# Sliding-window attention scores: the key remainder held in both partition halves so that the correction product contracts over all 128 partitions

A Trainium2 kernel in Tile, reviewed for correctness before it was run.

## The reference

~~~python
import jax, jax.numpy as jnp
from jax import lax
import numpy as np
D_MODEL = 1024
BATCH = 1
SEQ = 1024
DEPTH = 1
HEAD_DIM = 64
D_MIX = D_MODEL
A_WIDTH = D_MIX // 4
A_HEADS = A_WIDTH // HEAD_DIM
B_WIDTH = D_MIX // 2
B_HEADS = B_WIDTH // HEAD_DIM
B_KV_HEADS = B_HEADS // 4
B_GROUP = B_HEADS // B_KV_HEADS
WINDOW = 128
C_WIDTH = D_MIX // 4
C_HEADS = C_WIDTH // HEAD_DIM
CHUNK = 64
D_FF = (11 * D_MODEL) // 4
CONV_WIDTH = 3
PLE_DIM = 256
ROPE_THETA = 10000.0
EPS = 1e-6
PART_SIZES = [A_WIDTH, A_WIDTH, A_WIDTH, A_WIDTH,
              B_WIDTH, B_KV_HEADS * HEAD_DIM, B_KV_HEADS * HEAD_DIM,
              C_WIDTH, C_WIDTH, C_WIDTH, C_WIDTH]
D_IN = int(sum(PART_SIZES))
SPLITS = [int(v) for v in np.cumsum(PART_SIZES)[:-1]]
kernel_name = "hybrid_hgrn2_swa_retention_trunk"
def _rmsnorm(x, gain=None):
    x32 = x.astype(jnp.float32)
    y = x32 * lax.rsqrt(jnp.mean(x32 * x32, axis=-1, keepdims=True) + EPS)
    if gain is not None:
        y = y * gain.astype(jnp.float32)
    return y
def _rope_tables(positions):
    inv = 1.0 / (ROPE_THETA ** (jnp.arange(0, HEAD_DIM, 2, dtype=jnp.float32) / HEAD_DIM))
    ang = positions.astype(jnp.float32)[..., None] * inv
    ang = jnp.concatenate([ang, ang], axis=-1)
    return jnp.cos(ang)[:, :, None, :], jnp.sin(ang)[:, :, None, :]
def _apply_rope(x, cos, sin):
    x = x.astype(jnp.float32)
    x1, x2 = jnp.split(x, 2, axis=-1)
    return x * cos + jnp.concatenate([-x2, x1], axis=-1) * sin
def _chunk(t):
    b, s, h, d = t.shape
    return t.reshape(b, s // CHUNK, CHUNK, h, d).transpose(0, 3, 1, 2, 4)
def _unchunk(t):
    b, h, n, c, d = t.shape
    return t.transpose(0, 2, 3, 1, 4).reshape(b, n * c, h, d)
def _hgrn2(q, f_logit, inp, g, lb, gnorm_gain):
    b, s, h, d = q.shape
    lb = lb.astype(jnp.float32).reshape(h, d)
    fl = f_logit.astype(jnp.float32)
    log_f = jnp.log(lb + (1.0 - lb) * jax.nn.sigmoid(fl))
    k = (1.0 - lb) * jax.nn.sigmoid(-fl)
    to_n = lambda t: jnp.moveaxis(_chunk(t.astype(jnp.float32)), 2, 0)
    qc, kc, vc, lfc = to_n(q), to_n(k), to_n(inp), to_n(log_f)
    mask3 = jnp.tril(jnp.ones((CHUNK, CHUNK), dtype=bool))[None, None, :, :, None]
    def step(state, xs):
        qn, kn, vn, lfn = xs
        bcum = jnp.cumsum(lfn, axis=2)
        diff = bcum[:, :, :, None, :] - bcum[:, :, None, :, :]
        dec = jnp.where(mask3, jnp.exp(jnp.where(mask3, diff, 0.0)), 0.0)
        scores = jnp.einsum('bhtk,bhsk,bhtsk->bhts', qn, kn, dec)
        o = jnp.einsum('bhts,bhsv->bhtv', scores, vn) \
            + jnp.einsum('bhtk,bhkv->bhtv', qn * jnp.exp(bcum), state)
        b_last = bcum[:, :, -1:, :]
        state = jnp.exp(b_last)[:, :, 0, :, None] * state \
            + jnp.einsum('bhsk,bhsv->bhkv', kn * jnp.exp(b_last - bcum), vn)
        return state, o
    s0 = jnp.zeros((b, h, d, inp.shape[-1]), jnp.float32)
    _, o = lax.scan(step, s0, (qc, kc, vc, lfc))
    o = _unchunk(jnp.moveaxis(o, 0, 2))
    o = _rmsnorm(o, gnorm_gain.reshape(h, -1)) * jax.nn.silu(g.astype(jnp.float32))
    return o.reshape(b, s, -1)
def _swa_sinks(q, k, v, sinks, cos, sin):
    b, s, hq, d = q.shape
    nb = s // WINDOW
    q = _apply_rope(q, cos, sin)
    k = _apply_rope(k, cos, sin)
    v = v.astype(jnp.float32)
    qb = q.reshape(b, nb, WINDOW, B_KV_HEADS, B_GROUP, d)
    def band(t):
        tp = jnp.pad(t, ((0, 0), (WINDOW, 0), (0, 0), (0, 0))).reshape(b, nb + 1, WINDOW, B_KV_HEADS, d)
        return jnp.concatenate([tp[:, :-1], tp[:, 1:]], axis=2)
    kb, vb = band(k), band(v)
    scores = jnp.einsum('bnqhgd,bnkhd->bnhgqk', qb, kb) * (d ** -0.5)
    qi = jnp.arange(WINDOW)[:, None]
    kj = jnp.arange(2 * WINDOW)[None, :]
    rel = qi + WINDOW - kj
    key_abs = jnp.arange(nb)[:, None, None] * WINDOW + kj[None] - WINDOW
    valid = ((rel >= 0) & (rel < WINDOW))[None] & (key_abs >= 0)
    scores = jnp.where(valid[None, :, None, None], scores, -jnp.inf)
    sink = jnp.broadcast_to(sinks.astype(jnp.float32).reshape(1, 1, B_KV_HEADS, B_GROUP, 1, 1),
                            scores.shape[:-1] + (1,))
    probs = jax.nn.softmax(jnp.concatenate([scores, sink], axis=-1), axis=-1)[..., :2 * WINDOW]
    o = jnp.einsum('bnhgqk,bnkhd->bnqhgd', probs, vb)
    return o.reshape(b, s, hq * d)
def _retention(q, k, v, g, cos, sin):
    b, s, h, d = q.shape
    q = _apply_rope(q, cos, sin)
    k = _apply_rope(k, cos, sin) * (d ** -0.5)
    qc, kc, vc = _chunk(q), _chunk(k), _chunk(v.astype(jnp.float32))
    log_g = jnp.log(1.0 - 2.0 ** (-5.0 - jnp.arange(h, dtype=jnp.float32)))
    idx = jnp.arange(CHUNK, dtype=jnp.float32)
    rel = idx[:, None] - idx[None, :]
    causal = rel >= 0
    dmat = jnp.where(causal[None], jnp.exp(jnp.where(causal[None], rel[None], 0.0) * log_g[:, None, None]), 0.0)
    intra = jnp.einsum('bhnid,bhnjd->bhnij', qc, kc) * dmat[None, :, None]
    o = jnp.einsum('bhnij,bhnjv->bhniv', intra, vc)
    k_dec = jnp.exp((CHUNK - 1.0 - idx)[None, :] * log_g[:, None])
    contrib = jnp.einsum('bhnjd,bhnjv->nbhdv', kc * k_dec[None, :, None, :, None], vc)
    chunk_decay = jnp.exp(CHUNK * log_g)[None, :, None, None]
    def step(state, u):
        return chunk_decay * state + u, state
    s0 = jnp.zeros((b, h, d, vc.shape[-1]), jnp.float32)
    _, s_before = lax.scan(step, s0, contrib)
    q_dec = jnp.exp((idx + 1.0)[None, :] * log_g[:, None])
    o = o + jnp.einsum('bhnid,nbhdv->bhniv', qc * q_dec[None, :, None, :, None], s_before)
    o = _unchunk(o)
    o = _rmsnorm(o) * jax.nn.silu(g.astype(jnp.float32))
    return o.reshape(b, s, -1)
def _conv_ffn(h, w_gate, w_up, conv_w, conv_b, w_down):
    gate = h @ w_gate
    gate = lax.conv_general_dilated(gate, conv_w[:, None, :].astype(gate.dtype), window_strides=(1,),
                                    padding=[(CONV_WIDTH - 1, 0)],
                                    dimension_numbers=('NWC', 'WIO', 'NWC'),
                                    feature_group_count=D_FF) + conv_b
    return (jax.nn.gelu(gate) * (h @ w_up)) @ w_down
def setup_inputs(seed: int = 0) -> dict:
    key = jax.random.key(seed)
    ks = jax.random.split(key, 20)
    nrm = lambda k, shape, scale: jax.random.normal(k, shape, jnp.float32) * scale
    x = nrm(ks[0], (BATCH, SEQ, D_MODEL), 1.0)
    p = nrm(ks[1], (DEPTH, BATCH, SEQ, PLE_DIM), 1.0)
    offset = jax.random.randint(ks[2], (BATCH, 1), 0, 4096, dtype=jnp.int32)
    positions = (offset + jnp.arange(SEQ, dtype=jnp.int32)[None, :]).astype(jnp.int32)
    return {
        "x": x,
        "p": p,
        "positions": positions,
        "attn_norm": 1.0 + nrm(ks[3], (DEPTH, D_MODEL), 0.02),
        "w_in": nrm(ks[4], (DEPTH, D_MODEL, D_IN), D_MODEL ** -0.5),
        "hgrn_lb": nrm(ks[5], (DEPTH, A_WIDTH), 0.5),
        "hgrn_gnorm": 1.0 + nrm(ks[6], (DEPTH, A_WIDTH), 0.02),
        "attn_sinks": nrm(ks[7], (DEPTH, B_HEADS), 1.0),
        "w_out": nrm(ks[8], (DEPTH, D_MIX, D_MODEL), 0.5 * D_MIX ** -0.5),
        "ffn_norm": 1.0 + nrm(ks[9], (DEPTH, D_MODEL), 0.02),
        "w_gate": nrm(ks[10], (DEPTH, D_MODEL, D_FF), D_MODEL ** -0.5),
        "w_up": nrm(ks[11], (DEPTH, D_MODEL, D_FF), D_MODEL ** -0.5),
        "conv_w": nrm(ks[12], (DEPTH, CONV_WIDTH, D_FF), CONV_WIDTH ** -0.5),
        "conv_b": nrm(ks[13], (DEPTH, D_FF), 0.02),
        "w_down": nrm(ks[14], (DEPTH, D_FF, D_MODEL), 0.5 * D_FF ** -0.5),
        "ple_norm": 1.0 + nrm(ks[15], (DEPTH, D_MODEL), 0.02),
        "w_ple_gate": nrm(ks[16], (DEPTH, D_MODEL, D_MODEL), D_MODEL ** -0.5),
        "w_ple_proj": nrm(ks[17], (DEPTH, PLE_DIM, D_MODEL), 0.5 * PLE_DIM ** -0.5),
        "final_norm": 1.0 + nrm(ks[18], (D_MODEL,), 0.02),
    }
def reference(x, p, positions, attn_norm, w_in, hgrn_lb, hgrn_gnorm, attn_sinks, w_out,
              ffn_norm, w_gate, w_up, conv_w, conv_b, w_down, ple_norm, w_ple_gate, w_ple_proj,
              final_norm):
    b, s, _ = x.shape
    dt = x.dtype
    cos, sin = _rope_tables(positions)
    lb_all = jnp.cumsum(jax.nn.softmax(hgrn_lb.astype(jnp.float32), axis=0), axis=0)
    lb_all = lb_all - lb_all[0:1]
    r = x
    for i in range(DEPTH):
        h = _rmsnorm(r, attn_norm[i]).astype(dt)
        z = h @ w_in[i]
        aq, af, ai, ag, bq, bk, bv, cq, ck, cv, cg = jnp.split(z, SPLITS, axis=-1)
        hd = lambda t: t.reshape(b, s, -1, HEAD_DIM)
        ya = _hgrn2(hd(aq), hd(af), hd(ai), hd(ag), lb_all[i], hgrn_gnorm[i])
        yb = _swa_sinks(hd(bq), hd(bk), hd(bv), attn_sinks[i], cos, sin)
        yc = _retention(hd(cq), hd(ck), hd(cv), hd(cg), cos, sin)
        mix = jnp.concatenate([ya, yb, yc], axis=-1).astype(dt)
        r = r + mix @ w_out[i]
        h2 = _rmsnorm(r, ffn_norm[i]).astype(dt)
        r = r + _conv_ffn(h2, w_gate[i], w_up[i], conv_w[i], conv_b[i], w_down[i])
        gate = jax.nn.sigmoid(_rmsnorm(r, ple_norm[i]).astype(dt) @ w_ple_gate[i])
        r = r + (p[i] @ w_ple_proj[i]) * gate
    return _rmsnorm(r, final_norm).astype(dt)
_drawn_inputs = setup_inputs
def setup_inputs(seed=0):
    import zlib
    import numpy as np
    out = dict(_drawn_inputs(seed))
    spreads = {}
    factors = {'attn_norm': 6.364,
     'hgrn_gnorm': 8.0,
     'attn_sinks': 200.0,
     'ffn_norm': 6.621,
     'conv_b': 21.901,
     'ple_norm': 200.0,
     'final_norm': 24.334,
     'p': 3.026,
     'w_ple_gate': 4.531,
     'w_ple_proj': 3.029}
    for name, (base, spread) in spreads.items():
        noise = np.random.default_rng([zlib.crc32(name.encode()), seed]).standard_normal(out[name].shape)
        drawn = base * np.exp(spread * noise) if base else spread * noise
        out[name] = __import__('jax').numpy.asarray(drawn.astype(out[name].dtype))
    for name, factor in factors.items():
        out[name] = (out[name] * factor).astype(out[name].dtype)
    return out
~~~

## The kernel before

This version passed the check below.

Parts that the change does not touch are left out, as marked.

~~~python
import functools
from contextlib import ExitStack
import numpy as np
import concourse.bass as bass
import concourse.tile as tile
from concourse import mybir
from concourse._compat import with_exitstack
F32 = mybir.dt.float32
F32R = mybir.dt.float32r
I32 = mybir.dt.int32
U8 = mybir.dt.uint8
AF = mybir.ActivationFunctionType
ALU = mybir.AluOpType
AX = mybir.AxisListType
PSUM = bass.MemoryType.PSUM
P = 128
T = 1024
D = 1024
KD = D // P
NC = T // P
NF = 22
EPS = 1e-6
H2 = 512
LEVELS = (1, 2, 4, 8, 16, 32, 64)
PIECES = ((0, 512), (512, 768), (768, 1024))
GROUPS = (5, 5, 5, 4, 3)
FT = ["af0", "aq0", "ai0", "af1", "aq1", "ai1", "ag0", "ck0", "cq0", "cv0", "ag1", "ck1", "cq1", "cv1",
      "bk", "bv", "bq0", "bq1", "bq2", "bq3", "cg0", "cg1"]
NS = 3
C_G1, C_G2, C_G3, C_G4 = 0, 8, 16, 24
C_CW, C_CB, C_GN, C_LB = 32, 32 + 66, 32 + 88, 32 + 90
N_SM = 32 + 92
TWO_PI = 2.0 * np.pi
# ... lines 34 to 42 left out
PI_PARTS = _parts()
MAGIC = float(1.5 * 2**23)
PI_IN = float(np.nextafter(np.float32(np.pi), np.float32(0)))
DBG = []
@with_exitstack
def trunk(ctx: ExitStack, tc: tile.TileContext, a, out, dbg):
    nc = tc.nc
    V, S, G, TE = nc.vector, nc.scalar, nc.gpsimd, nc.tensor
    cp = ctx.enter_context(tc.tile_pool(name="const", bufs=1))
    big = ctx.enter_context(tc.tile_pool(name="big", bufs=16))
    wp = ctx.enter_context(tc.tile_pool(name="wp", bufs=2))
    ps = ctx.enter_context(tc.tile_pool(name="ps", bufs=1, space=PSUM))
# ... lines 55 to 57 left out
    def pg(name):
        return ps.tile([P, H2], F32, tag="g", bufs=3, name=name)
    def b1(name):
        return ps.tile([P, H2], F32, tag="b1", bufs=5, name=name)
    def half(h):
        return slice(h * H2, (h + 1) * H2)
    def chunk(c):
        return slice(c * P, (c + 1) * P)
    def split_w(raw, shape, name, e=V):
        hi = wp.tile(shape, F32R, tag="whi", bufs=2, name=f"wh_{name}")
        S.copy(hi, raw)
        lo = wp.tile(shape, F32R, tag="wlo", bufs=2, name=f"wl_{name}")
        e.tensor_tensor(out=lo, in0=raw, in1=hi.bitcast(F32), op=ALU.subtract)
        return hi, lo
    def load_w(src, nk, name, n=P, e=V):
        with tc.high_priority(offset=3000):
            raw = wp.tile([P, nk, n], F32, tag="wraw", bufs=1, name=f"wr_{name}")
            nc.sync.dma_start(raw, src)
            return split_w(raw, [P, nk, n], name, e)
    def mm3(o, wh, wl, xh, xl, first, last):
        TE.matmul(o, wh, xh, start=first, stop=False)
        TE.matmul(o, wh, xl, start=False, stop=False)
        TE.matmul(o, wl, xh, start=False, stop=last)
    ident = cp.tile([P, P], F32, name="ident")
    small = cp.tile([P, N_SM], F32, name="small")
    ones = cp.tile([P, 2], F32, name="ones")
    lmask = cp.tile([P, 8, P], U8, name="lmask")
    rmask = cp.tile([P, 4, P], F32, name="rmask")
    qdec = cp.tile([P, 2, P], F32, name="qdec")
    kdec = cp.tile([P, 4], F32, name="kdec")
    wmask = cp.tile([P, P], F32, name="wmask")
    tmask = cp.tile([P, 2, P], F32, name="tmask")
    rope = cp.tile([P, 2], F32, name="rope")
    sink = cp.tile([P, 8], F32, name="sink")
    nsink = cp.tile([P, 8], F32, name="nsink")
    rs1 = cp.tile([P, T], F32, tag="rs", bufs=1, name="rs1")
# ... lines 94 to 96 left out
    def rsqrt(y, v, n, pool):
        h = pool.tile([P, n], F32, tag="rq_h", bufs=2, name="rq_h")
        t = pool.tile([P, n], F32, tag="rq_t", bufs=2, name="rq_t")
# ... lines 100 to 108 left out
    def rms_bc(acc, rs, cols, name, rest=None):
        n = (cols.stop - cols.start) // P
        pt = b1(f"ss_{name}")
        for c in range(n):
            ac = slice(cols.start + c * P, cols.start + (c + 1) * P)
            TE.matmul(pt[:, c:c + 1], acc[:, ac], ones[:, 0:1], start=True, stop=rest is None)
            if rest is not None:
                TE.matmul(pt[:, c:c + 1], rest[:, ac], ones[:, 0:1], start=False, stop=True)
        v = cp.tile([P, 8], F32, tag="rb_v", bufs=2, name=f"rb_v{name}")
        y = cp.tile([P, 8], F32, tag="rb_y", bufs=2, name=f"rb_y{name}")
        V.tensor_scalar(out=v[:, :n], in0=pt[:, :n], scalar1=1.0 / D, scalar2=EPS, op0=ALU.mult, op1=ALU.add)
        rsqrt(y[:, :n], v[:, :n], n, cp)
        for c0 in range(0, n, 4):
            pb = b1(f"rb_{name}")
            m = min(4, n - c0)
            for c in range(m):
                TE.matmul(pb[:, chunk(c)], y[:, c0 + c:c0 + c + 1].to_broadcast([P, P]), ident,
                          start=True, stop=True)
            if rs is None:
                return pb[:, :m * P]
            S.copy(rs[:, cols.start + c0 * P:cols.start + (c0 + m) * P], pb[:, :m * P])
    att = tc.tile_pool(name="att", bufs=1)
    ap = att.__enter__()
    xh, xl = [], []
    acc = ap.tile([P, T], F32, tag="zq", bufs=2, name="acc1")
    first = [[(pg if n * 2 + h < 3 else b1)(f"z_{FT[n]}{h}") for h in range(2)] for n in range(NS)]
    S.copy(ones[:, 1:2], ones[:, 0:1])
    idle = ap.tile([P, H2], F32, tag="st", bufs=2, name="idle")
    V.memset(idle, 0.0)
    pt = b1("idle")
    for _ in range(5):
        TE.matmul(pt[:, :256], idle[:, :P], idle[:, :256], start=True, stop=True)
    S.dma_start(small, a["small"])
    with tc.high_priority(offset=100000):
        xs = [ap.tile([P, T], F32, tag="zg", bufs=4, name=f"x{k}") for k in range(4)]
        xs += [ap.tile([P, T], F32, tag=t, bufs=1, name=f"x{4 + k}") for k, t in enumerate(("ob", "zo"))]
        both = ap.tile([P, 2, T], F32, tag="ob2", bufs=1, name="x67")
        xs += [both[:, k, :] for k in range(2)]
        for k in range(KD):
            x = xs[k]
            hi = big.tile([P, T], F32R, tag="big", name=f"xh{k}")
            lo = big.tile([P, T], F32R, tag="big", name=f"xl{k}")
            if k % 2 == 0:
                raw = ap.tile([P, 2, NS * P], F32, tag=("s0", "s1", "kt", "zt")[k // 2], bufs=1, name=f"wr_s{k}")
# ... lines 153 to 157 left out
            for h in range(2):
                S.mul(hi[:, half(h)], x[:, half(h)], col(C_G1 + k))
                V.scalar_tensor_tensor(out=lo[:, half(h)], in0=x[:, half(h)], scalar=col(C_G1 + k),
                                       in1=hi[:, half(h)].bitcast(F32), op0=ALU.mult, op1=ALU.subtract)
            if k == 0:
                S.square(acc, x)
            else:
                sq = ap.tile([P, T], F32, tag="zv", bufs=2, name=f"sq{k}")
# ... lines 166 to 169 left out
            for n in range(NS):
                for h in range(2):
                    w = slice(n * P, n * P + P)
                    mm3(first[n][h], wh[:, k % 2, w], wl[:, k % 2, w], hi[:, half(h)], lo[:, half(h)],
                        k == 0, k == KD - 1)
# ... lines 175 to 177 left out
    lm32 = ap.tile([P, 8, P], I32, tag="zF", bufs=1, name="lm32")
# ... lines 179 to 182 left out
    def project(name, post):
# ... lines 184 to 193 left out
        yield 2.6
    def mixed_in(work, fill, ratio):
        owed = 0.0
        fill = iter(fill)
# ... lines 198 to 209 left out
    def zt(name, tag, bufs):
        return ap.tile([P, T], F32, tag=tag, bufs=bufs, name=name)
# ... lines 212 to 215 left out
    def transposed(src, name, evac):
        for h in range(2):
            pt = b1(f"{name}{h}")
            for c in range(4):
                TE.transpose(pt[:, chunk(c)], src[:, chunk(h * 4 + c)], ident)
            evac(h, pt.rearrange("p (c d) -> p c d", c=4))
    def token_major(src, name, tag, bufs):
        t = ap.tile([P, NC, P], F32, tag=tag, bufs=bufs, name=name)
# ... lines 224 to 231 left out
    def head_out(po, dst):
        pv = po.rearrange("p (c d) -> p c d", c=NC)
        sq = ap.tile([P, NC, 64], F32, tag="kt", bufs=1, name="hsq")
        S.square(sq, pv)
        v = ap.tile([P, NC], F32, tag="hv", bufs=2, name="hv")
        y = ap.tile([P, NC], F32, tag="hy", bufs=2, name="hy")
# ... lines 238 to 242 left out
    def states(kt, vt, decay, name):
        st = ap.tile([P, NC, 2, 64], F32, tag="st", bufs=2, name=f"st{name}")
        for hd in range(2):
            G.memset(st[hd * 64:hd * 64 + 64, :, 1 - hd, :], 0.0)
        yield st
        for c0 in (0, 4):
            n = min(4, NC - 1 - c0)
            pu = b1(f"u{name}")
            for c in range(n):
                TE.matmul(pu[:, chunk(c)], kt[:, c0 + c, :], vt[:, c0 + c, :], start=True, stop=True)
            for c in range(c0, c0 + n):
                for hd in range(2):
                    r = slice(hd * 64, hd * 64 + 64)
                    u = pu[r, (c - c0) * P + hd * 64:(c - c0) * P + hd * 64 + 64]
                    if c == 0:
                        V.tensor_copy(st[r, 1, hd, :], u)
                    else:
                        V.scalar_tensor_tensor(out=st[r, c + 1, hd, :], in0=st[r, c, hd, :], scalar=decay(hd, c),
                                               in1=u, op0=ALU.mult, op1=ALU.add)
            yield 0.9
    def mixed(zo, sT, kt, vt, q, decay, name):
        steps = states(kt, vt, decay, name)
        st = next(steps)
        yield from steps
        for h in range(2):
            po = b1(f"po{name}{h}")
            for c in range(h * 4, h * 4 + 4):
                o = po[:, chunk(c - h * 4)]
                if c:
                    TE.matmul(o, q[:, chunk(c)], st[:, c, :, :].rearrange("p e d -> p (e d)"), start=True, stop=False)
                for hd in range(2):
                    r = slice(hd * 64, hd * 64 + 64)
                    TE.matmul(o[:, r], sT[hd][:, chunk(c)], vt[:, c, r], start=c == 0, stop=c == 0 or hd == 1)
                yield 0.6
            head_out(po, zo[:, h * 4:h * 4 + 4, :])
    def split(src, gain, name, e=V, parts=1):
        hi, lo = [big.tile([P, T], F32R, tag="big", name=x + name) for x in "hl"]
        for i in range(parts):
            c = slice(i * T // parts, (i + 1) * T // parts)
            if gain is None:
                S.copy(hi[:, c], src[:, c])
                e.tensor_tensor(out=lo[:, c], in0=src[:, c], in1=hi[:, c].bitcast(F32), op=ALU.subtract)
            else:
                S.mul(hi[:, c], src[:, c], gain)
                V.scalar_tensor_tensor(out=lo[:, c], in0=src[:, c], scalar=gain, in1=hi[:, c].bitcast(F32),
                                       op0=ALU.mult, op1=ALU.subtract)
        return hi, lo
    def gated(zo, g, gain, name):
# ... lines 291 to 299 left out
    lbt = cp.tile([P, 2], F32, name="lbt")
    oml = cp.tile([P, 2], F32, name="oml")
    V.tensor_tensor(out=lbt, in0=small[:, C_LB:C_LB + 2], in1=small[:, C_LB:C_LB + 2], op=ALU.subtract)
    S.activation(lbt, lbt, AF.Exp)
    V.reciprocal(oml, lbt)
    V.tensor_tensor(out=lbt, in0=lbt, in1=oml, op=ALU.mult)
    V.tensor_tensor(out=lbt, in0=lbt, in1=lbt, op=ALU.subtract)
    V.tensor_scalar(out=oml, in0=lbt, scalar1=-1.0, scalar2=1.0, op0=ALU.mult, op1=ALU.add)
    def hgrn_f(j, of):
# ... lines 309 to 316 left out
    def hgrn_q(j, o):
        q = ap.tile([P, 2, T], F32, tag=("qs", "ob2")[j], bufs=1, name=f"q{j}")
        for hd in range(2):
            r = slice(hd * 64, hd * 64 + 64)
            G.memset(q[r, 1 - hd, :], 0.0)
        for h in range(2):
            for hd in range(2):
                r = slice(hd * 64, hd * 64 + 64)
                V.tensor_tensor(out=q[r, hd, half(h)], in0=o[h][r], in1=rs1[r, half(h)], op=ALU.mult)
        return q
    def hgrn(j, zo, f, q, k, v):
# ... lines 328 to 331 left out
        def diagonal(h):
            for hd in range(2):
                r = slice(hd * 64, hd * 64 + 64)
                pt = b1(f"l{j}d{h}{hd}")
                for c in range(4):
                    tk = chunk(h * 4 + c)
                    TE.matmul(pt[:, chunk(c)], k[r, tk], q[r, hd, tk], start=True, stop=True)
                V.tensor_tensor(out=sT[hd][:, half(h)].rearrange("p (c t) -> p c t", c=4),
                                in0=pt.rearrange("p (c t) -> p c t", c=4),
                                in1=ident[:, None, :].to_broadcast([P, 4, P]), op=ALU.mult)
        def level(n, h):
# ... lines 343 to 345 left out
            for c in range(4):
                t0 = (h * 4 + c) * P
                TE.matmul(pt[:keys, chunk(c)], k[:, t0:t0 + keys], odd(n, q[:, :, t0:t0 + P]), start=True, stop=True)
            for hd in range(2):
                sv = sT[hd][:, half(h)].rearrange("p (c t) -> p c t", c=4)
                pv = pt.rearrange("p (c e t) -> p c e t", c=4, e=2)[:, :, hd, :]
                if m >= 32:
                    for x in range(0, P, 2 * m):
                        S.copy(sv[x:x + m, :, x + m:x + 2 * m], pv[x:x + m, :, x // 2:x // 2 + m])
                else:
                    V.copy_predicated(odd(n, sv), odd(n, lmask[:, n + 1:n + 2, :]).to_broadcast([P, 4, 64 // m, m]),
                                      pv.rearrange("p c (b m) -> p c b m", m=m))
        for h in range(2):
            diagonal(h)
            qv = q[:, :, half(h)]
            V.tensor_tensor(out=qv, in0=qv, in1=f[:, None, half(h)].to_broadcast([P, 2, H2]), op=ALU.mult)
            yield 1.75
        fm, off = f, 0
        for n, m in enumerate(LEVELS):
            nb = H2 // (2 * m)
            for h in range(2):
                level(n, h)
                fv = fm[:, 2 * nb * h:2 * nb * (h + 1)].rearrange("p (b two) -> p b two", two=2)
                qv = odd(n, q[:, :, half(h)])
                kv = k[:, half(h)].rearrange("p (b two m) -> p b two m", two=2, m=m)
                V.tensor_tensor(out=qv, in0=qv, in1=fv[:, None, :, 0:1].to_broadcast([P, 2, nb, m]), op=ALU.mult)
                G.tensor_tensor(out=kv[:, :, 0, :], in0=kv[:, :, 0, :], in1=fv[:, :, 1:2].to_broadcast([P, nb, m]),
                                op=ALU.mult)
                V.tensor_tensor(out=fs[:, off + nb * h:off + nb * h + nb], in0=fv[:, :, 0], in1=fv[:, :, 1],
                                op=ALU.mult)
                yield 1.5
            fm, off = fs[:, off:off + 2 * nb], off + 2 * nb
        vt = token_major(v, f"va{j}", "zv", 2)
        yield 0.9
        kt = token_major(k, f"ka{j}", "kt", 1)
        yield 0.9
        qp = zt(f"qp{j}", "zq", 2)
        for hd in range(2):
            r = slice(hd * 64, hd * 64 + 64)
            S.copy(qp[r], q[r, hd, :])
        yield from mixed(zo, sT, kt, vt, qp, lambda hd, c: fm[hd * 64:hd * 64 + 64, c:c + 1], f"a{j}")
    cosT = cp.tile([P, T], F32, name="cosT")
    sinT = cp.tile([P, T], F32, name="sinT")
    def rope_tables():
        pi = zt("posi", "zg", 4)
        ang = zt("ang", "ob", 1)
        n = zt("angn", "zg", 4)
        S.dma_start(pi.bitcast(I32), a["pos"].to_broadcast([P, T]))
        V.tensor_copy(ang, pi.bitcast(I32))
        V.tensor_scalar(out=ang, in0=ang, scalar1=rope[:, 0:1], scalar2=None, op0=ALU.mult)
        V.tensor_scalar(out=n, in0=ang, scalar1=float(1.0 / TWO_PI), scalar2=MAGIC, op0=ALU.mult, op1=ALU.add)
        V.tensor_scalar(out=n, in0=n, scalar1=MAGIC, scalar2=None, op0=ALU.subtract)
        for c in PI_PARTS:
            V.scalar_tensor_tensor(out=ang, in0=n, scalar=-c, in1=ang, op0=ALU.mult, op1=ALU.add)
        V.tensor_scalar(out=ang, in0=ang, scalar1=PI_IN, scalar2=-PI_IN, op0=ALU.min, op1=ALU.max)
        S.activation(sinT, ang, AF.Sin, scale=rope[:, 1:2])
        S.activation(n, ang, AF.Abs)
        V.tensor_scalar(out=n, in0=n, scalar1=-1.0, scalar2=float(np.pi / 2), op0=ALU.mult, op1=ALU.add)
        S.activation(cosT, n, AF.Sin)
        for t in (cosT, sinT):
            G.tensor_tensor(out=t, in0=t, in1=rs1, op=ALU.mult)
    def roped(o, name, tag, bufs):
        z = zt(name, tag, bufs)
        t = zt("t" + name, "ob" if name in ("ck0", "cq0") else "zf", 1)
        for h in range(2):
            for i in range(4):
                j = i ^ 1
                S.copy(t[32 * j:32 * j + 32, half(h)], o[h][32 * i:32 * i + 32])
            V.tensor_tensor(out=z[:, half(h)], in0=o[h], in1=cosT[:, half(h)], op=ALU.mult)
        G.tensor_tensor(out=t, in0=t, in1=sinT, op=ALU.mult)
        V.tensor_tensor(out=z, in0=z, in1=t, op=ALU.add)
        return z
    def retention(j, zo, k, q, v):
        sT = [zt(f"sc{j}{hd}", f"s{hd}", 1) for hd in range(2)]
        kt = ap.tile([P, NC, P], F32, tag="kt", bufs=1, name=f"kc{j}")
        def evac(h, pt):
            V.tensor_tensor(out=kt[:, h * 4:h * 4 + 4, :].rearrange("p c (e d) -> p c e d", e=2),
                            in0=pt.rearrange("p c (e d) -> p c e d", e=2),
                            in1=kdec[:, None, 2 * j:2 * j + 2, None].to_broadcast([P, 4, 2, 64]), op=ALU.mult)
        for h in range(2):
            for hd in range(2):
                r = slice(hd * 64, hd * 64 + 64)
                pt = b1(f"sc{j}{h}{hd}")
                for c in range(4):
                    tk = chunk(h * 4 + c)
                    TE.matmul(pt[:, chunk(c)], k[r, tk], q[r, tk], start=True, stop=True)
                V.tensor_tensor(out=sT[hd][:, half(h)].rearrange("p (c t) -> p c t", c=4),
                                in0=pt.rearrange("p (c t) -> p c t", c=4),
                                in1=rmask[:, 2 * j + hd:2 * j + hd + 1, :].to_broadcast([P, 4, P]), op=ALU.mult)
            yield 1.75
        qv = q.rearrange("p (c t) -> p c t", c=NC)
        G.tensor_tensor(out=qv, in0=qv, in1=qdec[:, j:j + 1, :].to_broadcast([P, NC, P]), op=ALU.mult)
        transposed(k, f"kc{j}", evac)
        yield 0.9
        vt = token_major(v, f"vc{j}", "zv", 2)
        yield 0.9
        yield from mixed(zo, sT, kt, vt, q, lambda hd, c: float((1.0 - 2.0 ** (-5.0 - (2 * j + hd))) ** P), f"c{j}")
    def window(k, vt, heads):
        ks2, kl = k
        todo = [(i, hd, n0) for i in range(4) for hd in range(2) for n0 in range(0, NC, 2)]
        live = {}
        def first(i, hd, n0):
            if hd == 0 and n0 == 0:
                live[i] = heads(i)
            if n0 == 0:
                live[i, hd] = [ap.tile([P, NC], F32, tag=t, bufs=2, name=f"{t}{i}{hd}") for t in ("bmx", "bden")]
            qs = live[i][0]
            mx, den = live[i, hd]
            r = slice(hd * 64, hd * 64 + 64)
            hh = i + 4 * hd
            pt = b1(f"sb{i}{hd}{n0}")
            pv = pt.rearrange("p (u b t) -> p u b t", u=2, b=2)
            sm = pv[:, :, 1, :]
            pr = ap.tile([P, 2, P], F32, tag="pr", bufs=2, name=f"pr{i}{hd}{n0}")
            for n in (n0, n0 + 1):
                ks = slice((n - 1) * P, (n + 1) * P) if n else slice(0, P)
                o = pv[:, n - n0, 0 if n else 1:, :]
                TE.matmul(o, qs[hd][:, chunk(n)], ks2[hd][:, ks], start=True, stop=False)
                TE.matmul(o, qs[hd][r, chunk(n)], kl[r, ks], start=False, stop=True)
            u0 = 0 if n0 else 1
            if not n0:
                V.tensor_tensor(out=sm[:, 0, :], in0=sm[:, 0, :], in1=wmask, op=ALU.add)
            V.copy_predicated(sm[:, u0:, :], lmask[:, 0:1, :].to_broadcast([P, 2 - u0, P]), pv[:, u0:, 0, :])
            V.tensor_reduce(out=mx[:, n0:n0 + 2], in_=sm, axis=AX.X, op=ALU.max)
            V.tensor_scalar(out=mx[:, n0:n0 + 2], in0=mx[:, n0:n0 + 2], scalar1=-0.125,
                            scalar2=nsink[:, hh:hh + 1], op0=ALU.mult, op1=ALU.min)
            for u in range(2):
                n = n0 + u
                S.activation(pr[:, u, :], sm[:, u, :], AF.Exp, bias=mx[:, n:n + 1], scale=0.125,
                             accum_out=den[:, n:n + 1])
            return pr
        def second(i, hd, n0, pr):
            tp = b1(f"tb{i}{hd}{n0}")
            pT = ap.tile([P, 2, 2, P], F32, tag="pT", bufs=3, name=f"pT{i}{hd}{n0}")
            for u in range(2):
                TE.transpose(tp[:, chunk(u)], pr[:, u, :], ident)
            for b in range(2):
                V.tensor_tensor(out=pT[:, b, :, :], in0=tp[:, :2 * P].rearrange("p (u t) -> p u t", u=2),
                                in1=tmask[:, b:b + 1, :].to_broadcast([P, 2, P]), op=ALU.mult)
            return pT
        def third(i, hd, n0, pT):
            r = slice(hd * 64, hd * 64 + 64)
            if n0 == 0:
                live["po"] = b1(f"pob{i}{hd}")
            po = live["po"]
            for u in range(2):
                n = n0 + u
                o = po[:, n * 64:n * 64 + 64]
                if n:
                    TE.matmul(o, pT[:, 0, u, :], vt[:, n - 1, r], start=True, stop=False)
                TE.matmul(o, pT[:, 1, u, :], vt[:, n, r], start=n == 0, stop=True)
            if n0 == NC - 2:
                mx, den = live[i, hd]
                hh = i + 4 * hd
                es = ap.tile([P, NC], F32, tag="bes", bufs=2, name=f"es{i}{hd}")
                S.activation(es, mx, AF.Exp, bias=sink[:, hh:hh + 1])
                V.tensor_tensor(out=den, in0=den, in1=es, op=ALU.add)
                V.reciprocal(den, den)
                V.tensor_tensor(out=live[i][1][:, :, r], in0=po.rearrange("p (c d) -> p c d", c=NC),
                                in1=den[:, :, None].to_broadcast([P, NC, 64]), op=ALU.mult)
        prs, pTs = {}, {}
        for x in range(len(todo) + 2):
            if x < len(todo):
                prs[x] = first(*todo[x])
                yield 0.65
            if 0 <= x - 1 < len(todo):
                pTs[x - 1] = second(*todo[x - 1], prs.pop(x - 1))
            if 0 <= x - 2:
                third(*todo[x - 2], pTs.pop(x - 2))
                yield 1.1
    def window_out(i, zo):
        hi = big.tile([P, T], F32R, tag="big", name=f"hmb{i}")
        lo = big.tile([P, T], F32R, tag="big", name=f"lmb{i}")
        def evac(h, pt):
            pt = pt.rearrange("p c d -> p (c d)")
            S.copy(hi[:, half(h)], pt)
            V.tensor_tensor(out=lo[:, half(h)], in0=pt, in1=hi[:, half(h)].bitcast(F32), op=ALU.subtract)
        transposed(zo.rearrange("p c d -> p (c d)"), f"mb{i}", evac)
        dump(f"mixb{i}", hi)
        return hi, lo
    with tc.high_priority(offset=100000):
        rms_bc(acc, rs1, slice(0, T), "x")
    got = {}
    def keep(name, fn):
        def post(o):
            got[name] = fn(o)
        return project(name, post)
    def tiles_of(*gens):
        for g in gens:
            yield from g
    def value(n, tag="zt", bufs=1):
        return keep(n, lambda o: plain(o, n, tag, bufs))
    def rot(n, tag):
        return keep(n, lambda o: roped(o, n, tag, 2))
    def gates(n):
        return keep(n, lambda o: gate(o, n))
    def out_tile(n, tag="zo"):
        return ap.tile([P, NC, P], F32, tag=tag, bufs=1, name=n)
    def gain(j):
        return small[:, C_GN + j:C_GN + j + 1]
    mix = []
    v = plain(first[2], "ai0", "zt", 1)
    f, k = hgrn_f(0, first[0])
    q = hgrn_q(0, first[1])
    z = out_tile("oa0")
    mixed_in(hgrn(0, z, f, q, k, v),
             tiles_of(keep("af1", lambda o: hgrn_f(1, o)), keep("aq1", lambda o: hgrn_q(1, o)),
                      value("ai1", "zq", 2), gates("ag0")), 1.3)
    mix.append(gated(z, got["ag0"], gain(0), "a0"))
    rope_tables()
    f, k = got["af1"]
    z = out_tile("oa1")
    mixed_in(hgrn(1, z, f, got["aq1"], k, got["ai1"]),
             tiles_of(rot("ck0", "zk"), rot("cq0", "zq"), value("cv0"), gates("ag1")), 1.3)
    mix.append(gated(z, got["ag1"], gain(1), "a1"))
    zc = [out_tile(f"oc{j}", ("zo", "zF")[j]) for j in range(2)]
    mixed_in(retention(0, zc[0], got["ck0"], got["cq0"], got["cv0"]),
             tiles_of(rot("ck1", "zk"), rot("cq1", "zq"), value("cv1")), 1)
    mixed_in(retention(1, zc[1], got["ck1"], got["cq1"], got["cv1"]),
             tiles_of(rot("bk", "zk"), value("bv"), rot("bq0", "zq")), 1)
    vb = token_major(got["bv"], "vb", "zv", 2)
    kl = ap.tile([P, T], F32R, tag="zv", bufs=2, name="kl")
    ks2 = [ap.tile([P, T], F32R, tag=f"s{hd}", bufs=1, name=f"kh{hd}") for hd in range(2)]
    for hd in range(2):
        r = slice(hd * 64, hd * 64 + 64)
        for x in (0, 64):
            S.copy(ks2[hd][x:x + 64], got["bk"][r])
        V.tensor_tensor(out=kl[r], in0=got["bk"][r], in1=ks2[hd][r].bitcast(F32), op=ALU.subtract)
    zb = [None] * 4
    def heads(i):
        q = []
        qs = ap.tile([P, 2, T], F32R, tag="qs", bufs=1, name=f"qs{i}")
        for hd in range(2):
            r = slice(hd * 64, hd * 64 + 64)
            o = slice(64 - hd * 64, P - hd * 64)
            t = qs[:, hd, :]
            S.copy(t[r], got[f"bq{i}"][r])
            V.tensor_tensor(out=t[o], in0=got[f"bq{i}"][r], in1=t[r].bitcast(F32), op=ALU.subtract)
            q.append(t)
        if i == 1:
            both = ap.tile([P, 2, NC, P], F32, tag="ob2", bufs=1, name="ob12")
            zb[1:3] = [both[:, x, :, :] for x in range(2)]
        elif i != 2:
            zb[i] = ap.tile([P, NC, P], F32, tag="zt" if i else "ob", bufs=1, name=f"ob{i}")
        return q, zb[i]
    mixed_in(window((ks2, kl), vb, heads),
             tiles_of(rot("bq1", "zq"), rot("bq2", "zq"), rot("bq3", "zq"), gates("cg0"), gates("cg1")), 1.0)
    mh = [split(mix[0], None, "a0", G), split(mix[1], None, "a1", G)]
    mh += [window_out(i, zb[i]) for i in range(4)]
    mh += [split(gated(zc[j], got[f"cg{j}"], None, f"c{j}"), None, f"c{j}") for j in range(2)]
    att.__exit__(None, None, None)
    fp = ctx.enter_context(tc.tile_pool(name="ffn", bufs=1))
    def rms_wide(acc, rs, name):
        for h in range(2):
            pt = b1(f"sw_{name}{h}")
            TE.matmul(pt, ones[:, 0:1].to_broadcast([P, P]), acc[:, half(h)], start=True, stop=True)
            tmp = fp.tile([P, T], F32, tag="cv", bufs=2, name=f"tw_{name}{h}")
            v, t, y = tmp[:, half(0)], tmp[:, half(1)], rs[:, half(h)]
            V.tensor_scalar(out=v, in0=pt, scalar1=-0.5 / D, scalar2=-0.5 * EPS, op0=ALU.mult, op1=ALU.add)
            S.activation(t, v, AF.Ln, scale=-2.0)
            S.activation(y, t, AF.Exp, scale=-0.5)
            V.tensor_tensor(out=t, in0=y, in1=y, op=ALU.mult)
            V.tensor_tensor(out=t, in0=t, in1=v, op=ALU.mult)
            V.scalar_tensor_tensor(out=y, in0=t, scalar=1.5, in1=y, op0=ALU.add, op1=ALU.mult)
    r = []
    r2 = []
    hs = []
    acc2 = fp.tile([P, T], F32, tag="gs", bufs=1, name="acc2")
    def sum_squares(acc, src, first, cols=slice(0, T), tag=("us", 1), e=G):
        if first:
            S.square(acc[:, cols], src[:, cols])
        else:
            sq = fp.tile([P, T], F32, tag=tag[0], bufs=tag[1], name="sq2")
            S.square(sq[:, cols], src[:, cols])
            e.tensor_tensor(out=acc[:, cols], in0=acc[:, cols], in1=sq[:, cols], op=ALU.add)
    for d in range(KD):
        wh, wl = load_w(a["w_out"][d], KD, f"wo{d}")
        if d % 2 == 0:
            r2.append(fp.tile([P, 2, T], F32, name=f"r{d}"))
        rt = r2[d // 2][:, d % 2, :]
        nc.sync.dma_start(rt, a["xT"][d])
        for h in range(2):
            o = pg(f"o{d}{h}")
            for k in range(KD):
                mm3(o, wh[:, k, :], wl[:, k, :], mh[k][0][:, half(h)], mh[k][1][:, half(h)], k == 0, k == KD - 1)
            V.tensor_tensor(out=rt[:, half(h)], in0=o, in1=rt[:, half(h)], op=ALU.add)
        dump(f"r{d}", rt)
        r.append(rt)
        hs.append(split(rt, col(C_G2 + d), f"h{d}", parts=1 + (d == KD - 1)))
        sum_squares(acc2, rt, d == 0)
    rs2 = cp.tile([P, T], F32, tag="rs", bufs=1, name="rs2")
    def mlp_up(f):
        g0, g1 = load_w(a["w_gu"][f, 0], KD, f"g{f}")
        u0, u1 = load_w(a["w_gu"][f, 1], KD, f"u{f}")
        og = [pg(f"g{f}{h}") for h in range(2)]
        ou = [b1(f"u{f}{h}") for h in range(2)]
        def mm(o, w0, w1, h, k):
            mm3(o[h], w0[:, k, :], w1[:, k, :], hs[k][0][:, half(h)], hs[k][1][:, half(h)], k == 0, k == KD - 1)
        if f == 0:
            for k in range(KD):
                for h in range(2):
                    mm(og, g0, g1, h, k)
        for o, w0, w1 in ((og, g0, g1), (ou, u0, u1))[f == 0:]:
            for h in range(2):
                for k in range(KD):
                    mm(o, w0, w1, h, k)
                if f == 0 and h == 0:
                    rms_wide(acc2, rs2, "r")
        gs = fp.tile([P, T], F32, tag="gs", bufs=1, name=f"gs{f}")
        cv = fp.tile([P, T], F32, tag="cv", bufs=2, name=f"cv{f}")
        us = fp.tile([P, T], F32, tag="us", bufs=1, name=f"us{f}")
        hi = fp.tile([P, T], F32R, tag="h3h", bufs=6, name=f"h3h{f}")
        lo = fp.tile([P, T], F32R, tag="h3l", bufs=6, name=f"h3l{f}")
        def w(j):
            return col(C_CW + 3 * f + j)
        for h in range(2):
            V.tensor_tensor(out=gs[:, half(h)], in0=og[h], in1=rs2[:, half(h)], op=ALU.mult)
        S.activation(cv, gs, AF.Identity, bias=col(C_CB + f), scale=w(2))
        V.scalar_tensor_tensor(out=cv[:, 1:], in0=gs[:, :T - 1], scalar=w(1), in1=cv[:, 1:],
                               op0=ALU.mult, op1=ALU.add)
        V.scalar_tensor_tensor(out=cv[:, 2:], in0=gs[:, :T - 2], scalar=w(0), in1=cv[:, 2:],
                               op0=ALU.mult, op1=ALU.add)
        S.activation(cv, cv, AF.Gelu_apprx_tanh)
        for h in range(2):
            V.tensor_tensor(out=us[:, half(h)], in0=ou[h], in1=rs2[:, half(h)], op=ALU.mult)
        V.tensor_tensor(out=us, in0=us, in1=cv, op=ALU.mult)
        S.copy(hi, us)
        V.tensor_tensor(out=lo, in0=us, in1=hi.bitcast(F32), op=ALU.subtract)
        return hi, lo
    def mlp_down(g, h3, after=None):
        n = len(h3)
        per = 2 if n <= 4 else 1
        for d in range(KD):
            if d % per == 0:
                wh, wl = load_w(a[f"w_dn{g}"][d // per], per * n, f"d{g}{d}")
            k0 = d % per * n
            for h in range(2):
# ... lines 683 to 691 left out
    def after(d):
        if d == 0:
            acc3.append(fp.tile([P, T], F32, tag="gs", bufs=1, name="acc3"))
        gs3.append(split(r[d], col(C_G3 + d), f"p{d}", parts=1 + (d == KD - 1)))
        sum_squares(acc3[0], r[d], d == 0, tag=("cv", 2), e=G if d < 6 else V)
    def slots(dt, name, i):
        return fp.tile([P, T], dt, tag=("h3h", "h3l")[i % 2], bufs=6, name=name)
    wpp = []
    wpg = []
    def load_embedding():
        for i in range(2):
            raw = fp.tile([P, T], F32, tag="pl", bufs=1, name=f"wpp{i}")
            nc.sync.dma_start(raw, a["w_pp"][i])
            hi, lo = slots(F32R, f"wph{i}", 0), slots(F32R, f"wpl{i}", 1)
            S.copy(hi, raw)
            G.tensor_tensor(out=lo, in0=raw, in1=hi.bitcast(F32), op=ALU.subtract)
            hi, lo = [x.rearrange("p (d k c) -> p d k c", d=4, k=2) for x in (hi, lo)]
            wpp.extend((hi[:, d], lo[:, d]) for d in range(4))
# ... lines 710 to 713 left out
    def load_p(n, t0, t1):
        x, hi, lo = [fp.tile([P, 2, H2], dt, tag=t, bufs=1, name=f"{t}{n}")[:, :, :t1 - t0]
                     for dt, t in ((F32, "pl"), (F32R, "us"), (F32R, "px"))]
        nc.sync.dma_start(x, a["pT"][:, :, t0:t1])
        S.copy(hi, x)
        (G if n == 0 else V).tensor_tensor(out=lo, in0=x, in1=hi.bitcast(F32), op=ALU.subtract)
        return hi, lo
    f0 = 0
# ... lines 722 to 729 left out
    rs3 = cp.tile([P, T], F32, tag="rs", bufs=1, name="rs3")
    acc4 = fp.tile([P, T], F32, tag="gs", bufs=1, name="acc4")
    def embed(n, t0, t1, parts, before):
        c = slice(t0, t1)
        w = t1 - t0
        ph, pl = parts
        e = G if n else V
        ops, ogs = [], []
        def gate_in(d):
            t = fp.tile([P, T], F32, tag="cv", bufs=2, name=f"pt{d}{n}")[:, :w]
# ... lines 740 to 767 left out
    def finish(n, t0, t1):
        c = slice(t0, t1)
        w = t1 - t0
        pb = rms_bc(acc4[:, c], None, slice(0, w), f"f{n}", last_sq[n])
        for d in range(0, KD, 2):
            V.tensor_tensor(out=r2[d // 2][:, :, c], in0=r2[d // 2][:, :, c],
# ... lines 774 to 781 left out
INV_FREQ = [float.fromhex(s) for s in (
# ... lines 783 to 787 left out
def constants():
# ... lines 789 to 805 left out
    ro[:, 0] = np.tile(INV_FREQ, 4)
# ... lines 807 to 811 left out
def columns():
    base = dict(aq=0, af=256, ai=512, ag=768, bq=1024, bk=1536, bv=1664, cq=1792, ck=2048, cv=2304, cg=2560)
    cols = []
    for n in FT:
# ... lines 816 to 861 left out
def kernel(**inputs):
    import concourse.bacc as _bacc
    from concourse.bass_utils import run_bass_kernel_spmd as _run
    nc = _bacc.Bacc("TRN2", target_bir_lowering=False, num_devices=1)
    arrays = layout(**{n: np.asarray(v) for n, v in inputs.items()})
    aps = {n: nc.dram_tensor(n, v.shape, mybir.dt.from_np(v.dtype), kind="ExternalInput").ap()
           for n, v in arrays.items()}
    out = nc.dram_tensor("out", (KD, P, T), F32, kind="ExternalOutput").ap()
    dbg = {n: nc.dram_tensor("dbg_" + n, s, F32, kind="ExternalOutput").ap() for n, s in DBG}
# ... lines 871 to 876 left out
~~~

## The change

The window scores are built from keys and queries split into a rounded high part and a low remainder, both float32r. The query tile of each head already stacks its high part in one 64-partition half and its low part in the other, against a key high part copied into both halves. The change lays the key remainder out the same way, in two tiles `kl2`, one per key/value head. Both score matmuls then contract over the full array and the low-by-low term is included, with no 64-row operand left.

~~~diff
--- before.py
+++ after.py
@@ -440,9 +440,9 @@
         vt = token_major(v, f"vc{j}", "zv", 2)
         yield 0.9
         yield from mixed(zo, sT, kt, vt, q, lambda hd, c: float((1.0 - 2.0 ** (-5.0 - (2 * j + hd))) ** P), f"c{j}")
     def window(k, vt, heads):
-        ks2, kl = k
+        ks2, kl2 = k
         todo = [(i, hd, n0) for i in range(4) for hd in range(2) for n0 in range(0, NC, 2)]
         live = {}
         def first(i, hd, n0):
             if hd == 0 and n0 == 0:
@@ -450,9 +450,8 @@
             if n0 == 0:
                 live[i, hd] = [ap.tile([P, NC], F32, tag=t, bufs=2, name=f"{t}{i}{hd}") for t in ("bmx", "bden")]
             qs = live[i][0]
             mx, den = live[i, hd]
-            r = slice(hd * 64, hd * 64 + 64)
             hh = i + 4 * hd
             pt = b1(f"sb{i}{hd}{n0}")
             pv = pt.rearrange("p (u b t) -> p u b t", u=2, b=2)
             sm = pv[:, :, 1, :]
@@ -460,9 +459,9 @@
             for n in (n0, n0 + 1):
                 ks = slice((n - 1) * P, (n + 1) * P) if n else slice(0, P)
                 o = pv[:, n - n0, 0 if n else 1:, :]
                 TE.matmul(o, qs[hd][:, chunk(n)], ks2[hd][:, ks], start=True, stop=False)
-                TE.matmul(o, qs[hd][r, chunk(n)], kl[r, ks], start=False, stop=True)
+                TE.matmul(o, qs[hd][:, chunk(n)], kl2[hd][:, ks], start=False, stop=True)
             u0 = 0 if n0 else 1
             if not n0:
                 V.tensor_tensor(out=sm[:, 0, :], in0=sm[:, 0, :], in1=wmask, op=ALU.add)
             V.copy_predicated(sm[:, u0:, :], lmask[:, 0:1, :].to_broadcast([P, 2 - u0, P]), pv[:, u0:, 0, :])
@@ -563,15 +562,16 @@
              tiles_of(rot("ck1", "zk"), rot("cq1", "zq"), value("cv1")), 1)
     mixed_in(retention(1, zc[1], got["ck1"], got["cq1"], got["cv1"]),
              tiles_of(rot("bk", "zk"), value("bv"), rot("bq0", "zq")), 1)
     vb = token_major(got["bv"], "vb", "zv", 2)
-    kl = ap.tile([P, T], F32R, tag="zv", bufs=2, name="kl")
+    kl2 = [ap.tile([P, T], F32R, tag="st", bufs=2, name=f"kl{hd}") for hd in range(2)]
     ks2 = [ap.tile([P, T], F32R, tag=f"s{hd}", bufs=1, name=f"kh{hd}") for hd in range(2)]
     for hd in range(2):
         r = slice(hd * 64, hd * 64 + 64)
         for x in (0, 64):
             S.copy(ks2[hd][x:x + 64], got["bk"][r])
-        V.tensor_tensor(out=kl[r], in0=got["bk"][r], in1=ks2[hd][r].bitcast(F32), op=ALU.subtract)
+        for x in (0, 64):
+            V.tensor_tensor(out=kl2[hd][x:x + 64], in0=got["bk"][r], in1=ks2[hd][r].bitcast(F32), op=ALU.subtract)
     zb = [None] * 4
     def heads(i):
         q = []
         qs = ap.tile([P, 2, T], F32R, tag="qs", bufs=1, name=f"qs{i}")
@@ -587,9 +587,9 @@
             zb[1:3] = [both[:, x, :, :] for x in range(2)]
         elif i != 2:
             zb[i] = ap.tile([P, NC, P], F32, tag="zt" if i else "ob", bufs=1, name=f"ob{i}")
         return q, zb[i]
-    mixed_in(window((ks2, kl), vb, heads),
+    mixed_in(window((ks2, kl2), vb, heads),
              tiles_of(rot("bq1", "zq"), rot("bq2", "zq"), rot("bq3", "zq"), gates("cg0"), gates("cg1")), 1.0)
     mh = [split(mix[0], None, "a0", G), split(mix[1], None, "a1", G)]
     mh += [window_out(i, zb[i]) for i in range(4)]
     mh += [split(gated(zc[j], got[f"cg{j}"], None, f"c{j}"), None, f"c{j}") for j in range(2)]
~~~

## The check

The check is the build for the chip, then a run in the instruction-level simulator with its race detector on. The run must end, and the outputs must be finite and agree with the reference within bounds. The ways it can end:

A. it passes
B. a data race: two accesses to the same memory (SBUF, PSUM or DRAM) that nothing orders, a PSUM bank conflict among them
C. a semaphore race: a wait that different increments can meet, or an increment or clear that is not ordered with a wait and can change what the wait sees
D. deadlock or hang: instructions wait on each other for ever, whether the build finds the cycle, the simulator stops, or the run times out
E. NaN or inf turns up in an output or on the way
F. wrong values: finite, but they differ from the reference by more than the check allows
G. a read of memory that was never written or still holds another tile's data, or an access out of bounds
H. the build refuses the kernel: no space, an operand or instruction that the hardware rules do not allow, or a check of the builder such as low-precision accumulation
I. the chip stops the program with an error

## The review, before the run

**Slots of `kl2` (least trusted).** The old `kl` used tag `zv`. The new pair uses `tag="st", bufs=2`.
- The visible `st` tiles, in write order, are `idle`, `sta0`, `sta1`, `stc0`, `stc1`, then `kl0` and `kl1`.
- `stc1` is last read by the `q[:, chunk(c)], st[:, c, :, :]` matmuls of `mixed` for retention 1. Those are emitted in the `mixed_in(retention(1, ...))` call that precedes the new code. Each new tile therefore waits only on earlier work, and tile release orders the overwrite after the last read.
- Both slots then stay taken through the window phase until the last scores of their heads, so any `st` tile first written there that those scores need would deadlock.
- The fills are `rot` and `gates`. `roped` uses `zq` and `zf`. `first`, `second` and `third` use `bmx`, `bden`, `pr`, `pT` and `bes`. `heads` uses `qs`, `ob2`, `zt` and `ob`.
- The bodies of `gate` and `project` are not shown. The `zg` tag with four buffers fits the four gates, and nothing visible suggests a temporary in `st`. This is the one suspicion not closed by a quoted line.

**Space.** `st` was already sized by `[P, NC, 2, 64]` F32, which is 8·2·64·4 = 4096 bytes per partition. `[P, T]` F32R is also 4096. `zv` keeps two buffers for `sq`, `va`, `vc` and `vb`. The pool does not grow. F32 and F32R already shared tags (`zv`, `s0`, `s1`, `qs`).

**Coverage of writes.** The loop `for x in (0, 64)` writes `kl2[hd][x:x + 64]` over all T columns, so all 128 partitions of both tiles are filled. The read `kl2[hd][:, ks]` meets no unwritten bytes. `qs[hd]` is full too: `t[r]` takes one half and `t[o]` the other, with `o` = 64:128 for head 0 and 0:64 for head 1.

**Algebra.** For head 0, `qs` holds q_hi in rows 0–63 and q_lo in rows 64–127. `ks2[0]` holds k_hi in both halves, so the first matmul gives q_hi·k_hi + q_lo·k_hi. The second now gives q_hi·k_lo + q_lo·k_lo. The old one gave q_hi·k_lo alone. Head 1 swaps the halves, which does not matter because both key halves are equal. The sum is the full product, slightly closer to the reference. The head mapping `hh = i + 4 * hd` is untouched.

**Vector operands.** In `in0=got["bk"][r], in1=ks2[hd][r].bitcast(F32)` both SBUF inputs start at the same partition, 0 or 64. This satisfies the rule in the Trainium skill, "VectorE: DVE Perf Modes", that two SBUF inputs of one instruction should start in the same quadrant. The output starts in another half for two of the four writes. `heads` already does that with `out=t[o]`, in code that passed.

**Order of writes and reads.** `S.copy` fills both halves of `ks2[hd]` before the subtraction reads `ks2[hd][r]`. The matmuls follow on TensorE. All of these are tile accesses, so the dependencies are tracked. No semaphore is written by hand.

**PSUM.** The output `o`, the bank `pt` and the start/stop flags are unchanged. Each `n` opens with `start=True` and closes with the second matmul before the next `n` opens. No accumulation group is left open when the next one clears the bank's bits (Trainium skill, "PSUM — Partial Sum Buffer"). Output shapes are still 256 columns, or 128 for `n == 0`.

**Matmul operands.** Stationary `[128, 128]` and moving `[128, 128 or 256]` are both F32R and both start at partition 0, as in the first matmul of the pair.

**Names.** `r` in `first` was used only in the replaced line, and `third` defines its own. `kl` has no remaining use: the unpacking and the `window((ks2, kl2), vb, heads)` call agree.

**Lifetime of `bk`.** `got["bk"]` is read by four subtractions instead of two. Its tag `zk` has no visible later tile, so no later tile of that tag waits on it.

Chances: A 0.94, B 0.01, C 0.003, D 0.02, E 0.003, F 0.01, G 0.004, H 0.008, I 0.002.

Forecast: A

## The result

The version passed the check. It also gave the right result on a Trainium2 chip.

## An earlier try

An earlier version of this change read memory that it had not written, or went out of bounds:

~~~text
RuntimeError: Attempt to read data for sbuf tensor kh1_2294 (id: 214) accessed memory that's potentially conflicting with
  - sc11_1934 (line 211, id: 182)
~~~

From that version to this one:

~~~diff
--- before.py
+++ after.py
@@ -563,18 +563,19 @@
     mixed_in(retention(1, zc[1], got["ck1"], got["cq1"], got["cv1"]),
              tiles_of(rot("bk", "zk"), value("bv"), rot("bq0", "zq")), 1)
     vb = token_major(got["bv"], "vb", "zv", 2)
     kl2 = [ap.tile([P, T], F32R, tag="st", bufs=2, name=f"kl{hd}") for hd in range(2)]
     ks2 = [ap.tile([P, T], F32R, tag=f"s{hd}", bufs=1, name=f"kh{hd}") for hd in range(2)]
     for hd in range(2):
         r = slice(hd * 64, hd * 64 + 64)
         for x in (0, 64):
             S.copy(ks2[hd][x:x + 64], got["bk"][r])
+        for x in (0, 64):
             V.tensor_tensor(out=kl2[hd][x:x + 64], in0=got["bk"][r], in1=ks2[hd][r].bitcast(F32), op=ALU.subtract)
     zb = [None] * 4
     def heads(i):
         q = []
         qs = ap.tile([P, 2, T], F32R, tag="qs", bufs=1, name=f"qs{i}")
         for hd in range(2):
             r = slice(hd * 64, hd * 64 + 64)
             o = slice(64 - hd * 64, P - hd * 64)
             t = qs[:, hd, :]
~~~

## Which parts matter

Each of these was run through the same check:

- the change without its part at lines 444 to 444 (from `ks2, kl = k`) of the kernel before: passed the check

## Why

**Order of the `ks2` writes and reads.** This is the place the earlier try decides. It ran the subtraction inside the same `for x in (0, 64)` loop as `S.copy(ks2[hd][x:x + 64], got["bk"][r])`.

For `hd = 0`, `r` is 0:64. The `x = 0` copy fills that half before either subtraction reads it, so nothing is wrong.

For `hd = 1`, `r` is 64:128. The `x = 0` copy fills only rows 0–63 of `ks2[1]`, and the subtraction then reads `ks2[hd][r]`, rows 64–127. Those are written only on the `x = 64` trip. The tile `kh1` has tag `s1`, whose previous user is `sc11`, so those rows still belonged to that tile. The message names exactly this pair: `kh1_2294` and `sc11_1934`.

A dependency tracker can order a read only after writes that precede it in the code. Here the needed write came later. The present version finishes both copies, then opens a second `for x in (0, 64)` for the subtractions. Every row of `ks2[hd]` is thus written before `ks2[hd][r]` is read, and this version passed.

**Coverage of `kl2`.** The matmul now reads `kl2[hd][:, ks]`, all 128 partitions. The subtraction writes `kl2[hd][x:x + 64]` for both values of `x`, over all T columns. Keeping the old single write to the `r` half would have left the other half unwritten or in an earlier tile's hands (not run).

**Slots.** `tag="st", bufs=2` is free at this point. The visible earlier users end with the `st` tiles of the two retention calls, whose last matmul reads precede the new code. No visible tile of the window phase uses the tag.

The old tag `zv` would have been a poor home for two tiles. `vb` takes one of its two slots before `kl2` is written and is read by `third` throughout the window phase. The first write of the second `kl2` tile would stand in code between those two. It would wait for `vb` or for the first `kl2` tile. The last reads of `vb` depend on scores that need the second tile, and so do those of the first `kl2` tile, through the single `qs` slot (not run).

**Values.** For head 0, `qs` holds the high part in rows 0–63 and the low part in rows 64–127; head 1 has them the other way round. Both halves of `ks2[hd]` and of `kl2[hd]` are equal, so the side does not matter. The two products give (q_hi + q_lo)·k_hi and (q_hi + q_lo)·k_lo, which sum to the whole product of the split parts. Start and stop flags and the output region are as before.

**The name in `window`.** Leaving `ks2, kl = k` in place also passed. `first` would then find `kl2` in the enclosing `trunk`, where the same list is bound before the generator runs. The rename in the unpacking line carries no correctness.

**Not settled.** The bodies of `gate` and `project` are left out above, so the passing build, rather than a quoted line, shows that no `st` slot asked for there ends in a deadlock. No run shown compares accuracy or speed with the version before.

## On a chip

The version also gave the right result on a Trainium2 chip, so for the run made there nothing stayed open. A simulator pass alone would not obviously cover the hang that "VectorE: DVE Perf Modes" describes for a Vector instruction whose two SBUF inputs start in different quadrants together with a later Vector instruction; by the code, `got["bk"][r]` and `ks2[hd][r]` both start at partition 0 or both at 64.

## The review in hindsight

The forecast was right. The step that mattered was "`S.copy` fills both halves of `ks2[hd]` before the subtraction reads `ks2[hd][r]`". That is precisely the property the earlier try lacked, and the review closed it by reading the two loops in order.

The review put its least trust in the `st` slots instead. It counted the visible users correctly and said openly which bodies it could not see; the passing run agrees.

The write order got a single sentence, followed shortly by "All of these are tile accesses, so the dependencies are tracked". Both are right for this version, where the copies stand before the subtractions. The second rests on the first: tracking does not help when the read stands before the write in the code. The review did not work out the `hd = 1` case, where `r` is the half copied second, which shows why two separate loops are used.

## What to carry to other kernels

When a loop fills a tile piece by piece and another instruction reads a fixed piece of it, check for each trip that the piece read is already written in code order. Try the index for which the piece read is the one written last: here, in a merged loop, `hd = 0` is in order by the code and `hd = 1` reads bytes that still belong to another tile. Tracked dependencies order a read after earlier writes only, so they do not repair a read placed too soon. When an operand is widened from half the partitions to all of them, check that the other half is written as well.
